# A change to a kernel

A Trainium2 kernel in raw Bass. Each change is traced through the code before it is run; then its result is given, and at the end why.

## The inputs

From the reference program:

~~~python
D_MODEL = 1024
BATCH = 1
SEQ = 256
DEPTH = 1
N_MIXERS = 2
RMS_EPS = 1e-6
GN_EPS = 1e-6
NEG_INF = -1e30
NSA_HEADS = 16
NSA_HEAD_DIM = 64
NSA_KV_GROUPS = 4
NSA_Q_PER_GROUP = NSA_HEADS // NSA_KV_GROUPS
NSA_WIDTH = NSA_HEADS * NSA_HEAD_DIM
NSA_KV_WIDTH = NSA_KV_GROUPS * NSA_HEAD_DIM
CMP_BLOCK = 32
CMP_STRIDE = 16
CMP_HIDDEN = 256
SLC_BLOCK = 64
SLC_TOPN = 16
SLC_Q_BLOCK = 32
WIN_SIZE = 512
WIN_Q_BLOCK = 128
FORCED_SCORE = 1e3
NSA_PROJ = NSA_WIDTH + 6 * NSA_KV_WIDTH + 3 * NSA_HEADS + 3 * NSA_WIDTH
REL_BUCKETS = 32
REL_MAX_DIST = 128
RET_HEADS = 4
RET_QK_DIM = 256
RET_V_DIM = 512
RET_QK_WIDTH = RET_HEADS * RET_QK_DIM
RET_WIDTH = RET_HEADS * RET_V_DIM
RET_CHUNK = 128
ROPE_BASE = 10000.0
RET_PROJ = 2 * RET_QK_WIDTH + 2 * RET_WIDTH
DEPTH_2 = 2
D_MIX = D_MODEL
SB_WIDTH = D_MIX // 2
CONV_WIDTH = D_MIX - SB_WIDTH
SB_HEAD_DIM = 64
SB_HEADS = SB_WIDTH // SB_HEAD_DIM
CONV_K = 3
Q_BLOCK = 128
D_FF = 7 * D_MODEL // 2
N_EXPERTS = 8
TOP_K = 2
def setup_inputs(seed=0):
    out = dict(first_inputs(seed))
    for name, value in second_inputs(seed + 1).items():
        if name != "x":
            out[name + "_2"] = value
    return out
def setup_inputs(seed=0):
    import zlib
    import numpy as np
    out = dict(_drawn_inputs(seed))
    spreads = {}
    factors = {'q_norm_g_2': 5.585,
     'k_norm_g_2': 4.736,
     'conv_b_2': 3.216,
     'attn_out_g_2': 2.892,
     'ple_norm_g_2': 81.075,
     'conv_out_g_2': 3.533,
     'ffn_norm_g_2': 4.069}
    for name, (base, spread) in spreads.items():
        noise = np.random.default_rng([zlib.crc32(name.encode()), seed]).standard_normal(out[name].shape)
        drawn = base * np.exp(spread * noise) if base else spread * noise
        out[name] = __import__('jax').numpy.asarray(drawn.astype(out[name].dtype))
    for name, factor in factors.items():
        out[name] = (out[name] * factor).astype(out[name].dtype)
    return out
~~~

## The kernel

This version passes the check below. Parts that the changes do not touch are left out, as marked.

~~~python
from contextlib import ExitStack
import numpy as np
import concourse.bass as bass
from concourse import mybir
F32 = mybir.dt.float32
F32R = mybir.dt.float32r
I32 = mybir.dt.int32
U32 = mybir.dt.uint32
ALU = mybir.AluOpType
ACT = mybir.ActivationFunctionType
AX = mybir.AxisListType.X
P = 128
S = 256
NT = S // P
D = 1024
KD = D // P
NB = 512
KU = 4
# ... lines 19 to 29 left out
FF = 3584
NFB = FF // NB
# ... lines 32 to 34 left out
SPL = 3
AHEAD = SPL - 1
UNITS_ROUND = 2 * NFB * 2 + FF // (KU * P) * 2
# ... lines 38 to 77 left out
    before = nsa + mix(0) + ffn("dense_w1_2", "dense_w3_2", "dense_w2_2") + ple(0) + mix(1)
    return before, ffn("moe_w1_2", "moe_w3_2", "moe_w2_2"), ple(1)
def first_unit_of():
    at, out = 0, {}
# ... lines 82 to 88 left out
def build(nc, t, out):
    U = first_unit_of()
    B = {}
# ... lines 92 to 95 left out
        B[name] = nblk
# ... lines 97 to 100 left out
    for name, n, units in (("kv_c", 1, 2), ("q", 2, 2), ("kv_s", 1, 2), ("kv_w", 1, 2), ("gate", 1, 1),
                           ("cmp", 2, 2), ("z", 6, 2), ("nsa_out", 2, 2), ("in0", 6, 2), ("o0", 4, 1),
                           ("ffn0", BLOCKS_ROUND, 2), ("in1", 6, 2), ("o1", 4, 1), ("ffn1", BLOCKS_ROUND, 2)):
# ... lines 104 to 109 left out
    before, per_round, after = weight_units()
    assert len(before) == U["ffn1"] and len(per_round) == UNITS_ROUND
    with ExitStack() as ctx:
        def sb(name, shape, dt=F32, scope=ctx):
            return scope.enter_context(nc.sbuf_tensor(name, shape, dt))
        def fill(name, used, scope=ctx):
            used = -(-used // 32) * 32
            if used % LINE:
                sb(name, [P, (LINE - used % LINE) // 4], scope=scope)
        fill("front", FRONT)
        raw = sb("raw", [P, RAW, KU * NB])
        whi = sb("whi", [P, SPL, KU * NB], F32R)
# ... lines 122 to 129 stand in the diff
            a, n = SMALL[name]
            return con[:, a:a + n]
        ident, ntri, nones, negm, stri, ones, place_ = (part("square")[:, i * P:(i + 1) * P] for i in range(7))
        keep = stri
        tril8, bdiag = part("tril"), part("diag")
        gains = part("gains").rearrange("p (i k) -> p i k", k=KD)
        ogain = part("ogain").rearrange("p (i k) -> p i k", k=KD)
        qkg = part("qkg").rearrange("p (i j) -> p i j", j=2)
        convw = part("convw").rearrange("p (i k j) -> p i k j", i=2, j=4)
        rw = part("rw").rearrange("p (k e) -> p k e", e=NE)
# ... lines 140 to 203 left out
        with ExitStack() as ff:
            gt = sb("gt", [P, NT, NB], scope=ff)
            ht = sb("ht", [P, NT, NB], scope=ff)
# ... lines 207 to 244 left out
        ps = ctx.enter_context(nc.psum_tensor("ps", [P, 8, NB], F32))
# ... lines 246 to 249 left out
        def sem(name, each_round=0):
            per[name] = each_round
            return ctx.enter_context(nc.semaphore(name))
        unit_loaded = [sem(f"unit_loaded{s}", 16 * UNITS_ROUND // RAW) for s in range(RAW)]
        high_done, low_done, half_used = (sem(n, 2 * UNITS_ROUND) for n in ("high_done", "low_done", "half_used"))
        banks_free = [sem(f"banks_free{i}", BLOCKS_ROUND // 2) for i in range(2)]
        hidden_turned, hidden_high, hidden_low = (
# ... lines 257 to 262 stand in the diff
        rows_cleared = sem("rows_cleared")
        rows_ready = sem("rows_ready")
        dispatched = sem("dispatched")
        rows_stored = [sem(f"rows_stored{half}", 16) for half in range(2)]
        xin_loaded = sem("xin_loaded", 16)
# ... lines 268 to 310 left out
        h_ready = sem("h_ready")
        first_gain_loaded = sem("first_gain_loaded")
        factor_diag_done = sem("factor_diag_done")
        factor_spread = sem("factor_spread")
        factor_copied = sem("factor_copied")
# ... lines 316 to 378 left out
        class Prog:
            def __init__(self):
                self.r, self.n, self.split, self.post = None, 0, 0, False
            def at(self, semaphore, n):
                k = per[semaphore.name]
                return n if self.r is None or not k else self.r * k + n
            def through(self, b):
                end = block_end[b] if not (self.post and b >= B["ple1"]) else U["ple1"] + last_ple_end[b - B["ple1"]]
                return self.at(half_used, 2 * end)
            def freed(self, b):
                count = len([x for x in range(b % 2, b + 1, 2) if x not in z_blocks])
                return self.at(banks_free[b % 2], count)
# ... lines 391 to 401 stand in the diff
        def turned(k, half, q):
            return 4 * (k - 1) + 2 * half + q + 1
        def normed(k, half, q):
            return 4 * (k - (k > 5)) + 2 * half + q + 1
        def tiles(half, q):
# ... lines 407 to 409 left out
        def mix_tile(j):
            return (j + KU) % KD
        def factor(T):
            return st[:, 8 + T:9 + T]
        def unit_columns(v, post):
            if (v >= U["ffn1"]) != post:
                return KU * NB if v >= U["o1"] else before[v][2] * before[v][4]
            _, _, nk, _, n = after[v - U["ffn1"]] if post else before[v]
            return nk * n
# ... lines 419 to 422 left out
        def _(sp):
            g = Prog()
            sp.dma_start(part("first"), t["small"][:, 0:FIRST]).then_inc(first_gain_loaded, 16)
# ... lines 426 to 428 left out
            def load(u, unit, e=None):
                n = unit[2] * unit[4]
                s = u % RAW
                if u >= RAW:
                    sp.wait_ge(low_done, g.at(low_done, 2 * (u - RAW + 1)))
# ... lines 434 to 440 left out
            def store(half, n, semaphore):
                sp.wait_ge(y_copied, g.at(y_copied, half + 1))
                sp.dma_start(y_dram[half][bass.ds(n, 1)].rearrange("a p n -> p (a n)"),
                             yo[:, half * NB:(half + 1) * NB]).then_inc(semaphore, 16)
            def round_loads(r, e):
                g.r = r
                for j, unit in enumerate(per_round):
# ... lines 448 to 451 left out
                    if j == 2 * NFB:
                        sp.wait_ge(dispatched, 64)
                        sp.wait_ge(gathered, g.at(gathered, 2))
                        sp.dma_start(xin[:], tokens_dram[bass.ds(r + 1, 1)].rearrange("a p d -> p (a d)"))\
                            .then_inc(xin_loaded, 16)
                for half in range(2):
                    sp.wait_ge(rows_stored[half], g.at(rows_stored[half], 16))
# ... lines 459 to 483 left out
        def _(pool):
            def small(semaphore, dst, src):
                pool.dma_start(dst, src).then_inc(semaphore, 16)
# ... lines 487 to 521 left out
            def fetch(k, T, half, dst, semaphore):
# ... lines 523 to 539 left out
            pool.tensor_tensor(h[:], h[:], y_low[:], ALU.add).then_inc(low_added, 1)
# ... lines 541 to 545 left out
        def _(act):
            g = Prog()
            def step(ins):
                g.n += 1
                ins.then_inc(act_step, 1)
                act.wait_ge(act_step, g.n)
            AC = nc.scalar.activation
            def split_to(u, then=None):
                while g.split <= u:
                    v = g.split
                    n = unit_columns(v, g.post)
                    act.wait_ge(unit_loaded[v % RAW], g.at(unit_loaded[v % RAW], 16 * (v // RAW + 1)))
                    for half in range(2):
                        if v >= SPL:
                            last = half if unit_columns(v - SPL, g.post) == n else 1
                            act.wait_ge(half_used, g.at(half_used, 2 * (v - SPL) + last + 1))
# ... lines 562 to 564 left out
                        AC(whi[:, v % SPL, c], raw[:, v % RAW, c], ACT.Copy).then_inc(high_done, 1)
# ... lines 566 to 579 left out
            def start_router(u):
# ... lines 581 to 584 left out
                AC(p_high_1[:], pt_in[:], ACT.Copy).then_inc(ph_done, 1)
                split_to(u + 1)
                for half in range(2):
                    b = B["o1"] + 2 + half
                    c = slice(half * NB, (half + 1) * NB)
                    for T in range(NT):
                        if half and T == 0:
                            act.wait_ge(h_row, 1)
                        else:
                            act.wait_ge(banks_free[b % 2], g.freed(b))
# ... lines 595 to 620 left out
            def flat(x):
                return x.rearrange("p a n -> p (a n)")
            def evac(b, dst, src=None, func=ACT.Copy):
                act.wait_ge(half_used, g.through(b))
                AC(dst, both(b) if src is None else src, func).then_inc(banks_free[b % 2], 1)
            def evac_scaled(b, k, dst, n=NB, func=ACT.Copy):
                act.wait_ge(half_used, g.through(b))
# ... lines 628 to 644 left out
            AC(revb[:], ps[0:NH, 4, 0:LREV], ACT.Copy).then_inc(rev_ready, 1)
            split_to(U["q"] + 1)
            b = B["kv_c"]
            act.wait_ge(half_used, g.through(b))
# ... lines 649 to 658 left out
            AC(xwh[:], xw[:], ACT.Copy).then_inc(window_high, 1)
            for i in range(2):
                split_to(U["kv_s"] + 2 * i + 3)
                b = B["kv_s"] + i
                act.wait_ge(half_used, g.through(b))
# ... lines 664 to 669 left out
                if i == 0:
                    act.wait_ge(q_turned, 1)
                    AC(flat(qT[:]), flat(ps[:, 4:8, :]), ACT.Copy).then_inc(qT_done, 1)
# ... lines 673 to 676 left out
            AC(kT[:].rearrange("p a g n -> p (a g n)"), flat(ps[:, 4:8, :]), ACT.Copy).then_inc(kT_done, 1)
# ... lines 678 to 685 left out
            def z_silu(n):
                b = B["z"] + n
                act.wait_ge(half_used, g.through(b))
# ... lines 689 to 696 left out
            def att(i):
# ... lines 698 to 700 left out
                nk = (T + 1) * P
                act.wait_ge(logits_done, i + 1)
                for r in range(RG):
                    ins = AC(sg[:, i % 2, r, 0:nk], sg[:, i % 2, r, 0:nk], ACT.Exp, scale=SC,
                             bias=ast_[:, i, 1, r:r + 1], accum_out=ast_[:, i, 2, r:r + 1])
                ins.then_inc(exp_done, 1)
            for kind, i in NSA_ORDER:
                if kind == "a":
                    att(i)
                elif kind == "s":
                    z_silu(i)
                elif kind == "z" and i % 2 == 0:
# ... lines 713 to 719 stand in the diff
                b = B["nsa_out"] + i
                c = slice(i * NB, (i + 1) * NB)
                split_to(U["in0"] + i)
                if i:
                    AC(st[:, 22:23], epst[:, 0:1], ACT.Sqrt)
                if i:
                    act.wait_ge(post_squares, 2)
                act.wait_ge(half_used, g.through(b))
                for T in range(NT):
                    o = (18 if i else 4) + T
                    if T:
                        act.wait_ge(post_product, i + 1)
                    ins = AC(zt[:, T, :], ps[:, pair(b) + T, :], ACT.Square, accum_out=st[:, o:o + 1])
                    ins.then_inc(post_squares, 1)
            act.wait_ge(post_squares, 4)
            act.wait_ge(post_summed, 1)
# ... lines 736 to 752 stand in the diff
            def expert(last_extra):
                ub, bb, fb = U["ffn1"], B["ffn1"], NFB
                def turn(f):
                    act.wait_ge(hidden_turned, g.at(hidden_turned, f + 1))
                    AC(mTh[:, f * KU:(f + 1) * KU, :], ps[:, 6 + f % 2, :].rearrange("p (k n) -> p k n", k=KU),
                       ACT.Copy).then_inc(hidden_high, 1)
                for f in range(NFB):
                    b = bb + 2 * f
                    split_to(ub + 4 * f + 1 + AHEAD)
                    act.wait_ge(half_used, g.through(b))
                    act.wait_ge(banks_free[(b - 1) % 2], g.freed(b - 1))
                    AC(gt[:, 0, :], ps[:, pair(b), :], ACT.Silu).then_inc(banks_free[b % 2], 1)
# ... lines 765 to 767 left out
                split_to(ub + 4 * NFB + 1 + AHEAD)
                turn(NFB - 1)
                split_to(ub + 4 * NFB + 5 + AHEAD)
                last_extra()
                def copy_result(half):
                    act.wait_ge(rows_stored[half], g.at(rows_stored[half], 16))
                    act.wait_ge(half_used, g.at(half_used, 2 * (U["ffn1"] + UNITS_ROUND - 1 + half)))
                    AC(yo[:, half * NB:(half + 1) * NB], ps[:, 4 + half, :], ACT.Copy).then_inc(y_copied, 1)
                split_to(ub + UNITS_ROUND - 1 + AHEAD, lambda: copy_result(0))
                copy_result(1)
            def mix(i):
# ... lines 779 to 785 left out
                for j in range(2):
                    split_to(iu + 2 * j + 1 + AHEAD)
                    evac_scaled(ib + j, 3 * i + 1, qk[:, j])
                    if j == 0:
                        act.wait_ge(factor_spread, 2 * i + 1)
                        AC(factor_cols, ps[:, 4, 0:S], ACT.Copy).then_inc(factor_copied, 1)
# ... lines 792 to 800 left out
                def log_part(hb):
# ... lines 802 to 807 left out
                    AC(spa[:], spa[:], ACT.Ln, bias=ones[:, 0:1]).then_inc(ln_done, 1)
# ... lines 809 to 821 left out
                act.wait_ge(banks_free[(ib + 5) % 2], g.freed(ib + 5))
# ... lines 823 to 847 left out
            def ple():
                ub, bb = U["ple0"], B["ple0"]
                start(3, ub)
                act.wait_ge(p_loaded, 16)
                AC(ptTh[:], pt_in[:], ACT.Copy).then_inc(ph_done, 1)
# ... lines 853 to 857 left out
            def last_ple():
                ub, bb = U["ple1"], B["ple1"]
# ... lines 860 to 870 left out
                for T in range(NT):
                    act.wait_ge(gate_row, T + 1)
                    AC(pg[:, 1, T], ps[:, pair(b) + T, :], ACT.Sigmoid, scale=factor(T)).then_inc(gate_row_made, 1)
# ... lines 874 to 884 left out
            def split_gathered(n):
                for half in range(2):
                    act.wait_ge(gathered, g.at(gathered, 2 * n + half + 1))
# ... lines 888 to 902 left out
        def _(dve):
            g = Prog()
            def step(ins):
                g.n += 1
                ins.then_inc(dve_step, 1)
                dve.wait_ge(dve_step, g.n)
            V = nc.vector
            def split_to(u):
                while g.split <= u:
                    v = g.split
                    n = unit_columns(v, g.post)
                    for half in range(2):
                        dve.wait_ge(high_done, g.at(high_done, 2 * v + half + 1))
                        c = slice(half * n // 2, (half + 1) * n // 2)
                        V.tensor_tensor(wlo[:, v % SPL, c], raw[:, v % RAW, c], whi[:, v % SPL, c].bitcast(F32),
                                        ALU.subtract).then_inc(low_done, 1)
# ... lines 919 to 1024 left out
            def att(i):
                if i < 16:
                    T, half = (i // 2) % 2, (i // 4) % 2
                    grp = 2 * half + i % 2
                    nk = (T + 1) * P
# ... lines 1030 to 1032 left out
                    for r in range(RG):
                        hh = grp * RG + r
                        bank = 4 + 2 * (i % 2) + r % 2
# ... lines 1036 to 1066 left out
            def z_product(n):
# ... lines 1068 to 1073 left out
                else:
                    step(V.tensor_tensor(ob[:, :, c], zt[:], ob[:, :, c], ALU.mult))
                    V.tensor_tensor(y[:, :, c], y[:, :, c], ob[:, :, c], ALU.add).then_inc(z_used, 1)
# ... lines 1077 to 1080 left out
            for kind, i in NSA_ORDER:
                if kind == "a":
                    att(i)
                elif kind == "y":
                    z_product(i)
                elif kind == "z" and i % 2 == 0:
# ... lines 1087 to 1095 stand in the diff
            for i in range(2):
                b = B["nsa_out"] + i
                c = slice(i * NB, (i + 1) * NB)
                split_to(U["in0"] + i)
                dve.wait_ge(half_used, g.through(b))
                for T in (1, 0):
                    if T == 0:
                        dve.wait_ge(post_squares, 2 * i + 1)
                    V.tensor_tensor(ob[:, T, c], ps[:, pair(b) + T, :], postg[:, c], ALU.mult)\
                        .then_inc(post_product if T else banks_free[b % 2], 1)
                if i == 0:
                    dve.wait_ge(post_squares, 2)
                    V.tensor_scalar(st[:, 4:6], st[:, 4:6], 1.0 / D, EPS, ALU.mult, ALU.add).then_inc(post_summed, 1)
            dve.wait_ge(post_product, 2)
            for b in (B["nsa_out"], B["nsa_out"] + 1):
                dve.wait_ge(banks_free[b % 2], g.freed(b))
            dve.wait_ge(post_root, 1)
            step(V.reciprocal(st[:, 10:12], st[:, 6:8]))
            for half in range(2):
                for q in range(2):
                    c = slice((half * KU + 2 * q) * P, (half * KU + 2 * q + 2) * P)
                    for T in range(NT):
                        ins = V.scalar_tensor_tensor(out=h[:, T, c], in0=ob[:, T, c], scalar=st[:, 10 + T:11 + T],
                                                     in1=h[:, T, c], op0=ALU.mult, op1=ALU.add)
                    ins.then_inc(h_ready, 1)
            def dense():
                ub, bb = U["ffn0"], B["ffn0"]
# ... lines 1123 to 1130 stand in the diff
                                    hTh[:, f * KU:(f + 1) * KU, :].bitcast(F32), ALU.subtract).then_inc(hidden_low, 1)
                for f in range(NFB):
                    split_to(ub + 4 * f + 1 + AHEAD)
                    b = bb + 2 * f
# ... lines 1135 to 1141 stand in the diff
                    b += 1
                    dve.wait_ge(gate_made, f + 1)
# ... lines 1144 to 1151 stand in the diff
                split_to(ub + UNITS_ROUND - 1)
                for j in range(2):
# ... lines 1154 to 1160 stand in the diff
                        turned_low(3, 0)
            def expert(extra):
                ub, bb = U["ffn1"], B["ffn1"]
                def turn(f):
                    dve.wait_ge(hidden_high, g.at(hidden_high, NFB + f + 1))
                    k = slice(f * KU, (f + 1) * KU)
                    V.tensor_tensor(mTl[:, k, :], ps[:, 6 + f % 2, :].rearrange("p (k n) -> p k n", k=KU),
                                    mTh[:, k, :].bitcast(F32), ALU.subtract).then_inc(hidden_low, 1)
                for f in range(NFB):
                    b = bb + 2 * f + 1
                    split_to(ub + 4 * f + 3 + AHEAD)
                    dve.wait_ge(half_used, g.through(b))
                    dve.wait_ge(banks_free[(b - 1) % 2], g.freed(b - 1))
                    V.tensor_tensor(ht[:, 0, :], gt[:, 0, :], ps[:, pair(b), :], ALU.mult)\
                        .then_inc(banks_free[b % 2], 1)
                    if f < NFB - 1:
                        split_to(ub + 4 * (f + 1) + 1 + AHEAD)
                        turn(f)
                split_to(ub + 4 * NFB + 1 + AHEAD)
                turn(NFB - 1)
                split_to(ub + 4 * NFB + 5 + AHEAD)
                extra()
                split_to(ub + UNITS_ROUND - 1 + AHEAD)
            def spread_factor(k, diagonal):
# ... lines 1185 to 1187 left out
                ins.then_inc(factor_diag_done, 1)
            def mix(i):
# ... lines 1190 to 1201 left out
                for j in range(2):
                    split_to(iu + 2 * j + 1 + AHEAD)
                    dve.wait_ge(banks_free[(ib + j) % 2], g.freed(ib + j))
# ... lines 1205 to 1219 left out
                dve.wait_ge(factor_copied, 2 * i + 1)
                step(V.tensor_tensor(factor_squares, factor_cols, factor_cols, ALU.mult))
                dve.wait_ge(banks_free[(ib + 3) % 2], g.freed(ib + 3))
# ... lines 1223 to 1239 left out
                dve.wait_ge(banks_free[(ib + 3) % 2], g.freed(ib + 3))
                dve.wait_ge(half_used, g.through(b))
# ... lines 1242 to 1244 left out
                dve.wait_ge(banks_free[b % 2], g.freed(b))
# ... lines 1246 to 1258 left out
                dve.wait_ge(half_used, g.through(b))
# ... lines 1260 to 1272 left out
                def add_part(b):
                    j = (b - B[f"o{i}"]) % 2
                    dve.wait_ge(half_used, g.through(b))
                    for T in range(NT):
                        c = slice(j * NB, (j + 1) * NB)
                        ins = V.scalar_tensor_tensor(out=h[:, T, c], in0=ps[:, pair(b) + T, :],
                                                     scalar=st[:, 28 + T:29 + T], in1=h[:, T, c], op0=ALU.mult,
                                                     op1=ALU.add)
                        if T == 0 and b == B["o1"] + 3:
                            ins.then_inc(h_row, 1)
                    ins.then_inc(banks_free[b % 2], 1)
# ... lines 1284 to 1286 left out
                V.tensor_copy(st[:, 24:26], ps[:, pair(B[f"o{i}"] + 1), 0:NT]).then_inc(conv_sums_copied, 1)
# ... lines 1288 to 1301 left out
                dve.wait_ge(banks_free[(B[f"o{i}"]) % 2], g.freed(B[f"o{i}"]))
                dve.wait_ge(banks_free[(B[f"o{i}"] + 1) % 2], g.freed(B[f"o{i}"] + 1))
# ... lines 1304 to 1321 left out
            def ple():
                ub, bb = U["ple0"], B["ple0"]
# ... lines 1324 to 1330 left out
                for j in range(2):
                    b = bb + 2 * j + 1
                    dve.wait_ge(banks_free[(b - 1) % 2], g.freed(b - 1))
                    dve.wait_ge(half_used, g.through(b))
# ... lines 1335 to 1338 left out
                    dve.wait_ge(banks_free[b % 2], g.freed(b))
                    c = slice(j * NB, (j + 1) * NB)
                    V.tensor_tensor(h[:, :, c], h[:, :, c], pm[:, 0], ALU.add).then_inc(h_half, 1)
# ... lines 1342 to 1352 left out
            def last_ple():
                ub, bb = U["ple1"], B["ple1"]
# ... lines 1355 to 1365 left out
                dve.wait_ge(banks_free[b % 2], g.freed(b))
                step(V.tensor_tensor(pm[:, 0], pm[:, 0], pg[:, 0], ALU.mult))
                V.tensor_tensor(h[:, :, 0:NB], h[:, :, 0:NB], pm[:, 0], ALU.add).then_inc(h_half, 1)
                for T in range(NT):
                    dve.wait_ge(gate_row_made, T + 1)
                    step(V.tensor_tensor(pm[:, 1, T], pm[:, 1, T], pg[:, 1, T], ALU.mult))
                    V.tensor_tensor(h[:, T, NB:D], h[:, T, NB:D], pm[:, 1, T], ALU.add).then_inc(h_last, 1)
# ... lines 1373 to 1460 left out
        def _(pe):
# ... lines 1462 to 1465 left out
            def split_view(u, nk, n):
                s = u % SPL
                return (whi[:, s, 0:nk * n].rearrange("p (k n) -> p k n", k=nk),
                        wlo[:, s, 0:nk * n].rearrange("p (k n) -> p k n", k=nk))
            def products(u, nk, n, hi, lo, k0, outs, first, last, middle=None, halves=(0, 1), norm=None):
                wh, wl = split_view(u, nk, n)
                for half in halves:
                    if half and middle:
                        middle()
                    ks = range(half * nk // 2, (half + 1) * nk // 2)
# ... lines 1476 to 1504 left out
            def block(u, b, hi, lo, kt=KD, n=NB, nt=NT, units=None, norm=None, between=None):
                bank = pair(b)
# ... lines 1507 to 1515 left out
            def start_block(b):
                back = b - 2 if b - 2 not in z_blocks else B["z"] - (2 if (b - B["z"]) % 2 == 0 else 1)
                if back >= 0:
                    pe.wait_ge(banks_free[back % 2], g.freed(back))
# ... lines 1520 to 1525 left out
            def turn_rows(k, half):
                if k in (2, 5):
# ... lines 1528 to 1530 left out
                    else:
                        pe.wait_ge(banks_free[b % 2], g.freed(b))
                elif k == 3:
                    pe.wait_ge(h_ready, 4 + half + 1)
# ... lines 1535 to 1543 left out
                for j, T in pairs:
                    if (k, half, j, T) == (5, 1, KU, 1):
                        pe.wait_ge(banks_free[b % 2], g.freed(b))
                    if k == 1 and j % 2 == 0 and T == 0:
                        pe.wait_ge(h_ready, j // 2 + 1)
# ... lines 1549 to 1563 left out
            pe.wait_ge(banks_free[(B["kv_c"]) % 2], g.freed(B["kv_c"]))
# ... lines 1565 to 1574 left out
            pe.wait_ge(banks_free[(B["q"]) % 2], g.freed(B["q"]))
            pe.wait_ge(banks_free[(B["q"] + 1) % 2], g.freed(B["q"] + 1))
# ... lines 1577 to 1580 left out
            pe.wait_ge(banks_free[(B["kv_s"]) % 2], g.freed(B["kv_s"]))
            pe.wait_ge(banks_free[(B["kv_w"]) % 2], g.freed(B["kv_w"]))
# ... lines 1583 to 1594 left out
            pe.wait_ge(banks_free[(B["cmp"]) % 2], g.freed(B["cmp"]))
            pe.wait_ge(banks_free[(B["cmp"] + 1) % 2], g.freed(B["cmp"] + 1))
# ... lines 1597 to 1645 left out
            def att(i):
# ... lines 1647 to 1660 left out
                if i < 16:
                    T, half, br = (i // 2) % 2, (i // 4) % 2, i // 8
                    grp = 2 * half + i % 2
                    nk = (T + 1) * P
# ... lines 1665 to 1706 left out
            def unit_T(u, b, v, norm=None):
                if v == 0:
                    start_block(b)
                wh, wl = split_view(u, KU, NB)
                for half in range(2):
                    if norm is not None and v == 0 and half:
                        turn_rows(norm, 1)
                    ks = range(half * KU // 2, (half + 1) * KU // 2)
                    pe.wait_ge(high_done, g.at(high_done, 2 * u + half + 1))
                    if norm is not None:
                        pe.wait_ge(xh_done, normed(norm, v, half))
                        for k in ks:
                            kk = v * KU + k
# ... lines 1720 to 1723 left out
                        pe.wait_ge(low_done, g.at(low_done, 2 * u + half + 1))
                        for k in ks:
                            kk = v * KU + k
                            for c in range(4):
                                o = ps[:, pair(b) + c // 2, (c % 2) * S:(c % 2 + 1) * S]
                                mm(o, wl[:, k, c * P:(c + 1) * P], xh[:, kk, :], start=False, stop=False,
                                   skip_group_check=True)
                        pe.wait_ge(xl_done, normed(norm, v, half))
                        for k in ks:
                            kk = v * KU + k
                            for c in range(4):
                                o = ps[:, pair(b) + c // 2, (c % 2) * S:(c % 2 + 1) * S]
                                ins = mm(o, wh[:, k, c * P:(c + 1) * P], xl[:, kk, :], start=False,
                                         stop=kk == KD - 1, skip_group_check=True)
                        ins.then_inc(half_used, 1)
                        continue
                    for k in ks:
                        kk = v * KU + k
                        for c in range(4):
                            o = ps[:, pair(b) + c // 2, (c % 2) * S:(c % 2 + 1) * S]
                            w_ = wh[:, k, c * P:(c + 1) * P]
                            mm(o, w_, xh[:, kk, :], start=kk == 0 and c % 2 == 0, stop=False, skip_group_check=True)
                            mm(o, w_, xl[:, kk, :], start=False, stop=False, skip_group_check=True)
                    pe.wait_ge(low_done, g.at(low_done, 2 * u + half + 1))
                    for k in ks:
                        kk = v * KU + k
                        for c in range(4):
                            o = ps[:, pair(b) + c // 2, (c % 2) * S:(c % 2 + 1) * S]
# ... lines 1752 to 1773 stand in the diff
                ub, bb = U["ffn1"], B["ffn1"]
                def turn_hidden(f):
                    pe.wait_ge(banks_free[(bb + 2 * f + 1) % 2], g.freed(bb + 2 * f + 1))
                    if f >= 2:
                        pe.wait_ge(hidden_low, g.at(hidden_low, NFB + f - 1))
                    for k in range(KU):
                        ins = turn(ps[:, 6 + f % 2, k * P:(k + 1) * P], ht[:, 0, k * P:(k + 1) * P])
                    ins.then_inc(hidden_turned, 1)
                def second_half():
                    pe.wait_ge(gather_low, g.at(gather_low, 2))
                for f in range(NFB):
                    block(ub + 4 * f, bb + 2 * f, *x, nt=1, between=second_half if f == 0 else None)
                    if f:
                        turn_hidden(f - 1)
                    block(ub + 4 * f + 2, bb + 2 * f + 1, *x, nt=1)
                u, nk = ub + 4 * NFB, FF // P
                for k0 in range(0, nk, KU):
                    if k0 == 0:
                        pe.wait_ge(hidden_low, g.at(hidden_low, 2 * NFB - 1))
                        pe.wait_ge(y_copied, g.at(y_copied, 2))
                    if k0 == KU:
                        turn_hidden(NFB - 1)
                    if k0 == 3 * KU:
                        extra()
                    if k0 == nk - KU:
                        pe.wait_ge(hidden_low, g.at(hidden_low, 2 * NFB))
# ... lines 1800 to 1802 left out
            def mix(i):
# ... lines 1804 to 1808 left out
                for j in range(3):
                    block(iu + 2 * j, ib + j, *X, norm=3 * i + 1 if j == 0 else None)
                    if j == 0:
                        pe.wait_ge(factor_diag_done, 2 * i + 1)
                        mm(ps[:, 4, 0:S], ones, factor_diag, start=True, stop=True).then_inc(factor_spread, 1)
                pe.wait_ge(qk_normed, 2 * i + 2)
                pe.wait_ge(factor_copied, 2 * i + 1)
# ... lines 1816 to 1832 left out
                def stick(hb):
                    pe.wait_ge(sp_done, 2 * i + hb + 1)
                    for a in range(4):
                        for o, w_, x in (((0, S), ntri, (0, S)), ((S, S + P), ntri, (S, S + P)),
                                         ((P, S), nones, (S, S + P)), ):
                            mm(ps[:, 4 + a, o[0]:o[1]], w_, spb[:, a, x[0]:x[1]], start=False, stop=False,
                               skip_group_check=True)
                        for c in (0, S):
                            ins = mm(ps[:, 4 + a, c:c + P], ident, negm, start=False, stop=c == S,
                                     skip_group_check=True)
# ... lines 1843 to 1870 left out
                unit_T(iu + 8, ib + 4, 0)
                unit_T(iu + 9, ib + 4, 1)
                unit_T(iu + 10, ib + 5, 0)
                stick(0)
                unit_T(iu + 11, ib + 5, 1)
# ... lines 1876 to 1878 left out
                sums(pair(B[f"o{i}"] + 1), KU)
# ... lines 1880 to 1887 left out
                project(2, (0,))
                pe.wait_ge(mix_squares, 2 * i + 2)
                pe.wait_ge(mixl_done, 2 * i + 2)
                sums(7, 0)
                project(2, (1,))
# ... lines 1893 to 1899 stand in the diff
                turn_rows(4, 0)
                block(ub + 5, bb + 3, tile_of(ptTh), tile_of(ptTl), kt=2)
            def keep_busy(n, u):
                for _ in range(n):
                    mm(ps[:, 5, :], order[:, 1, :], whi[:, u % SPL, 0:NB], start=True, stop=True)
            def last_ple():
                ub, bb = U["ple1"], B["ple1"]
                pe.wait_ge(pl_done, 2)
                for j in range(2):
                    block(ub + j, bb + j, tile_of(p_high_1), tile_of(p_low_1), kt=2)
                pe.wait_ge(high_done, g.at(high_done, 2 * (ub + 2) + 2))
                pe.wait_ge(y_copied, g.at(y_copied, 2))
                keep_busy(6, ub + 2)
                turn_rows(6, 0)
                block(ub + 2, bb + 2, *X, norm=6)
                b = bb + 3
                start_block(b)
                for T in range(NT):
                    o, rows = ps[:, pair(b) + T, :], slice(T * P, (T + 1) * P)
                    for u in (ub + 4, ub + 5):
                        wh, wl = split_view(u, KU, NB)
                        pe.wait_ge(high_done, g.at(high_done, 2 * u + 2))
                        for k in range(KU):
                            kk = (u - ub - 4) * KU + k
                            mm(o, xh[:, kk, rows], wh[:, k, :], start=kk == 0, stop=False)
                            mm(o, xl[:, kk, rows], wh[:, k, :], start=False, stop=False)
                        pe.wait_ge(low_done, g.at(low_done, 2 * u + 2))
                        for k in range(KU):
                            kk = (u - ub - 4) * KU + k
# ... lines 1929 to 1935 left out
            pe.wait_ge(high_done, 2 * U["ffn1"] + 2)
# ... lines 1937 to 1948 left out
            pe.wait_ge(banks_free[(B["o1"] + 2) % 2], g.freed(B["o1"] + 2))
            pe.wait_ge(banks_free[(B["o1"] + 3) % 2], g.freed(B["o1"] + 3))
# ... lines 1951 to 1957 left out
            def turn_tokens():
                pe.wait_ge(xin_loaded, g.at(xin_loaded, 16))
                pe.wait_ge(hidden_low, g.at(hidden_low, 2 * NFB))
# ... lines 1961 to 1976 left out
            with pe.Fori(0, rounds) as r:
                g.r = r
                pe.wait_ge(gather_low, g.at(gather_low, 1))
# ... lines 1980 to 2012 left out
def packed_weights(given):
    def unit(u):
        name, k0, nk, c0, n = u
# ... lines 2016 to 2018 left out
    before, per_round, after = weight_units()
# ... lines 2020 to 2024 left out
    for j, (name, k0, nk, c0, n) in enumerate(per_round):
# ... lines 2026 to 2089 left out
~~~

## The check

Each version is built for the chip and then run in the instruction-level simulator with its race detector on. The run must end, and the outputs must be finite and agree with the reference within bounds. A version can fail by a data race, a semaphore race, a deadlock, NaN or inf, wrong values, a read of memory that it has not written, or a refusal by the build. The simulator fills memory that was never written with NaN and refuses most reads of bytes that still belong to an earlier tile.

## Change 1, to the kernel above

~~~diff
--- before.py
+++ after.py
@@ -122,8 +122,8 @@
         wlo = sb("wlo", [P, SPL, KU * NB], F32R)
         h = sb("h", [P, NT, D])
         tok = sb("tok", [P, NT, D])
-        xh = sb("xh", [P, KD, S], F32R)
-        xl = sb("xl", [P, KD, S], F32R)
+        xx = sb("xx", [P, KD, 2, S], F32R)
+        xh, xl = xx[:, :, 0, :], xx[:, :, 1, :]
         con = sb("con", [P, SMALL_WORDS])
         fill("con_end", 4 * SMALL_WORDS)
         def part(name):
@@ -257,6 +257,9 @@
             sem(n, NFB) for n in ("hidden_turned", "hidden_high", "hidden_low"))
         act_step, dve_step = sem("act_step"), sem("dve_step")
         gate_made = sem("gate_made")
+        gate_scaled = sem("gate_scaled")
+        gate_part = sem("gate_part")
+        hidden_part = sem("hidden_part")
         hidden_made = sem("hidden_made")
         pick_done = sem("pick_done")
         zeros_set = sem("zeros_set")
@@ -391,11 +394,13 @@
         def pair(b):
             return 2 * (b % 2)
         dense_diag, dense_cols = tok[:, 0, 0:S], tok[:, 0, S:2 * S]
+        def wide(b):
+            return 4 * ((b - B["ffn0"]) % 2)
+        def dense_out(T, half):
+            return ps[:, 2 * half + T, :]
+        spread_place = ps[:, pair(B["ffn0"] + 1), 0:S]
         def turned_place(k, j):
-            if k == 3:
-                bank = 4 + j // KU + 2 * (j % KU // 2)
-            else:
-                bank = 4 + j // 2
+            bank = 4 + j // 2
             return ps[:, bank, (j % 2) * S:(j % 2 + 1) * S]
         def pv_place(j):
             return ps[:, 4 + 2 * j:6 + 2 * j, 3 * P:4 * P]
@@ -713,7 +718,8 @@
                     split_to(U["z"] + i // 2 + AHEAD)
             for half in range(2):
                 act.wait_ge(y_turned, half + 1)
-                AC(flat(xh[:, half * KU:(half + 1) * KU]), flat(ps[:, 4 + 2 * half:6 + 2 * half, :]), ACT.Copy)\
+                AC(xh[:, half * KU:(half + 1) * KU, :],
+                   ps[:, 4 + 2 * half:6 + 2 * half, :].rearrange("p b (k n) -> p (b k) n", n=S), ACT.Copy)\
                     .then_inc(yh_done, 1)
             split_to(U["nsa_out"] + 3)
             for i in range(2):
@@ -736,17 +742,26 @@
             for T in range(NT):
                 ins = AC(st[:, 6 + T:7 + T], st[:, 18 + T:19 + T], ACT.Sqrt, scale=1.0 / D, bias=st[:, 4 + T:5 + T])
             ins.then_inc(post_root, 1)
+            def copy_part(b, dst, free, n):
+                act.wait_ge(half_used, g.through(b))
+                if n:
+                    act.wait_ge(free, n)
+                return AC(dst[:].rearrange("p t n -> p (t n)").rearrange("p (k n) -> p k n", n=S),
+                          ps[:, wide(b):wide(b) + 4, S:2 * S], ACT.Copy)
             def dense():
                 ub, bb = U["ffn0"], B["ffn0"]
                 for f in range(NFB):
                     split_to(ub + 4 * f + 1 + AHEAD)
                     if f == 0:
                         act.wait_ge(factor_spread, 2)
-                        AC(dense_cols, ps[:, 4, 0:S], ACT.Copy).then_inc(factor_copied, 1)
+                        AC(dense_cols, spread_place, ACT.Copy).then_inc(factor_copied, 1)
                     b = bb + 2 * f
-                    act.wait_ge(banks_free[b % 2], g.freed(b))
+                    if f:
+                        copy_part(b, gt, hidden_made, f).then_inc(gate_part, 1)
+                    act.wait_ge(gate_scaled, f + 1)
                     AC(gt[:], gt[:], ACT.Silu).then_inc(gate_made, 1)
                     split_to(ub + 4 * f + 3 + AHEAD)
+                    copy_part(b + 1, ht, hidden_low, f).then_inc(hidden_part, 1)
                     act.wait_ge(hidden_made, f + 1)
                     AC(flat(hTh[:, f * KU:(f + 1) * KU, :]), flat(ht[:]), ACT.Copy).then_inc(hidden_high, 1)
                 split_to(ub + UNITS_ROUND - 1)
@@ -1087,9 +1102,9 @@
                     split_to(U["z"] + i // 2 + AHEAD)
             for half in range(2):
                 dve.wait_ge(yh_done, half + 1)
-                V.tensor_tensor(xl[:, half * KU:(half + 1) * KU].rearrange("p k n -> p (k n)"),
-                                ps[:, 4 + 2 * half:6 + 2 * half, :].rearrange("p b n -> p (b n)"),
-                                xh[:, half * KU:(half + 1) * KU].rearrange("p k n -> p (k n)").bitcast(F32),
+                V.tensor_tensor(xl[:, half * KU:(half + 1) * KU, :],
+                                ps[:, 4 + 2 * half:6 + 2 * half, :].rearrange("p b (k n) -> p (b k) n", n=S),
+                                xh[:, half * KU:(half + 1) * KU, :].bitcast(F32),
                                 ALU.subtract).then_inc(yl_done, 1)
             split_to(U["nsa_out"] + 3)
             dve.wait_ge(postg_loaded, 16)
@@ -1123,8 +1138,9 @@
                 cols = dense_cols.unsqueeze(1).broadcast_to([P, 4, S])
                 gate_, hidden = (x[:].rearrange("p t n -> p (t n)").rearrange("p (k n) -> p k n", n=S)
                                  for x in (gt, ht))
-                def product(b):
-                    return ps[:, pair(b):pair(b) + 2, :].rearrange("p b (k n) -> p (b k) n", n=S)
+                def add_part(b, dst, part, n):
+                    dve.wait_ge(part, n)
+                    return V.tensor_tensor(dst, ps[:, wide(b):wide(b) + 4, 0:S], dst, ALU.add)
                 def low(f):
                     dve.wait_ge(hidden_high, f + 1)
                     V.tensor_tensor(hTl[:, f * KU:(f + 1) * KU, :], hidden,
@@ -1135,7 +1151,13 @@
                     if f == 0:
                         dve.wait_ge(factor_copied, 2)
                     dve.wait_ge(half_used, g.through(b))
-                    V.tensor_tensor(gate_, product(b), cols, ALU.mult).then_inc(banks_free[b % 2], 1)
+                    if f == 0:
+                        V.tensor_copy(gate_, ps[:, pair(b):pair(b) + 2, :].rearrange("p b (k n) -> p (b k) n", n=S))\
+                            .then_inc(banks_free[b % 2], 1)
+                    else:
+                        add_part(b, gate_, gate_part, f).then_inc(banks_free[b % 2], 1)
+                    dve.wait_ge(banks_free[b % 2], g.freed(b))
+                    V.tensor_tensor(gate_, gate_, cols, ALU.mult).then_inc(gate_scaled, 1)
                     if f:
                         low(f - 1)
                     split_to(ub + 4 * f + 3 + AHEAD)
@@ -1144,8 +1166,9 @@
                     dve.wait_ge(half_used, g.through(b))
                     if f:
                         dve.wait_ge(hidden_low, f)
-                    V.tensor_tensor(hidden, product(b), gate_, ALU.mult).then_inc(banks_free[b % 2], 1)
+                    add_part(b, hidden, hidden_part, f + 1).then_inc(banks_free[b % 2], 1)
                     dve.wait_ge(banks_free[b % 2], g.freed(b))
+                    step(V.tensor_tensor(hidden, hidden, gate_, ALU.mult))
                     V.tensor_tensor(hidden, hidden, cols, ALU.mult).then_inc(hidden_made, 1)
                 split_to(ub + 4 * NFB + 1 + AHEAD)
                 low(NFB - 1)
@@ -1154,7 +1177,7 @@
                     dve.wait_ge(half_used, 2 * (U["ple0"] - 1 + j))
                     c = slice(j * NB, (j + 1) * NB)
                     for T in range(NT):
-                        ins = V.tensor_tensor(h[:, T, c], h[:, T, c], ps[:, 4 + 2 * T + j, :], ALU.add)
+                        ins = V.tensor_tensor(h[:, T, c], h[:, T, c], dense_out(T, j), ALU.add)
                     ins.then_inc(h_ready, 1)
                     if j == 0:
                         split_to(U["ple0"])
@@ -1752,22 +1775,48 @@
                             ins = mm(o, wl[:, k, c * P:(c + 1) * P], xh[:, kk, :], start=False,
                                      stop=kk == KD - 1, skip_group_check=True)
                     ins.then_inc(half_used, 1)
+            def wide_unit(u, b, v):
+                if v == 0:
+                    start_block(b)
+                wh, wl = split_view(u, KU, NB)
+                for half in range(2):
+                    ks = range(half * KU // 2, (half + 1) * KU // 2)
+                    pe.wait_ge(high_done, g.at(high_done, 2 * u + half + 1))
+                    for k in ks:
+                        kk = v * KU + k
+                        for c in range(4):
+                            mm(ps[:, wide(b) + c, :], wh[:, k, c * P:(c + 1) * P],
+                               xx[:, kk].rearrange("p a n -> p (a n)"), start=kk == 0, stop=False,
+                               skip_group_check=True)
+                    pe.wait_ge(low_done, g.at(low_done, 2 * u + half + 1))
+                    for k in ks:
+                        kk = v * KU + k
+                        for c in range(4):
+                            ins = mm(ps[:, wide(b) + c, 0:S], wl[:, k, c * P:(c + 1) * P], xh[:, kk, :], start=False,
+                                     stop=kk == KD - 1, skip_group_check=True)
+                    ins.then_inc(half_used, 1)
             def dense():
                 ub, bb = U["ffn0"], B["ffn0"]
-                for b in range(2 * NFB):
+                for v in range(2):
+                    unit_T(ub + v, bb, v, norm=2)
+                pe.wait_ge(factor_diag_done, 2)
+                pe.wait_ge(banks_free[(bb - 1) % 2], g.freed(bb - 1))
+                mm(spread_place, ones, dense_diag, start=True, stop=True).then_inc(factor_spread, 1)
+                for b in range(1, 2 * NFB):
+                    if b == 2:
+                        pe.wait_ge(factor_copied, 2)
                     for v in range(2):
-                        unit_T(ub + 2 * b + v, bb + b, v, norm=2 if b == 0 else None)
-                    if b == 0:
-                        pe.wait_ge(factor_diag_done, 2)
-                        mm(ps[:, 4, 0:S], ones, dense_diag, start=True, stop=True).then_inc(factor_spread, 1)
+                        wide_unit(ub + 2 * b + v, bb + b, v)
                 u, nk = ub + 4 * NFB, FF // P
-                pe.wait_ge(factor_copied, 2)
+                pe.wait_ge(banks_free[bb % 2], g.freed(bb + 2 * NFB - 2))
                 for k0 in range(0, nk, KU):
                     pe.wait_ge(hidden_low, k0 // KU + 1)
                     for half in range(2):
                         last = k0 == nk - KU and half == 1
+                        if last:
+                            pe.wait_ge(banks_free[(bb + 1) % 2], g.freed(bb + 2 * NFB - 1))
                         products(u, KU, NB, tile_of(hTh), tile_of(hTl), k0,
-                                 [ps[:, 4 + 2 * T + half, :] for T in range(NT)], k0 == 0, k0 == nk - KU,
+                                 [dense_out(T, half) for T in range(NT)], k0 == 0, k0 == nk - KU,
                                  (lambda: turn_rows(3, 0)) if last else None)
                         u += 1
             def expert(x, hx, extra):
@@ -1893,7 +1942,9 @@
                 project(3, middle=lambda: turn_rows(3 * i + 2, 0))
             def ple():
                 ub, bb = U["ple0"], B["ple0"]
+                pe.wait_ge(h_ready, 4 + 1)
                 block(ub, bb, *X, norm=3)
+                pe.wait_ge(h_ready, 4 + 2)
                 pe.wait_ge(pl_done, 1)
                 block(ub + 2, bb + 1, tile_of(ptTh), tile_of(ptTl), kt=2)
                 block(ub + 3, bb + 2, *X)
~~~

### Trace

1. Hunks in order.
- `xh`, `xl` become strided views of `xx` [P, KD, 2, S]; the size is unchanged.
- Three semaphores are added: `gate_scaled`, `gate_part`, `hidden_part`.
- New helpers: `wide(b)` (banks 0-3 or 4-7), `dense_out` (banks 0-3) and `spread_place`. `turned_place` loses its k==3 case.
- ACT and DVE `y` copies are written in 3-D form.
- ACT dense: `copy_part` moves columns S:2S of four banks into `gt` or `ht`.
- DVE dense: adds columns 0:S, then scales; the residual add reads `dense_out`.
- PE: `wide_unit`, a new dense loop, the down projection into banks 0-3, and two `h_ready` waits in `ple`.

2. Block numbers. The widths 1,2,1,1,1,2,6,2,6,4 sum to 26, so B["ffn0"]=26 if numbering starts at 0. Then pair(26)=0 (banks 0,1), and `spread_place` is bank 2, columns 0:256. wide(26)=0, wide(27)=4, wide(28)=0, wide(39)=4.

3. Views. `xx[:, kk]` is 2x256 contiguous words, so `rearrange("p a n -> p (a n)")` gives 512 columns, one bank of fp32 output. The `y` copies no longer merge k with n: `ps[:, 4:6, :]` as "p b (k n) -> p (b k) n" is [P,4,256], the same as `xh[:, 0:4, :]`. ACT and DVE may both read PSUM, and the outputs are SBUF. Other uses of `xh` lie partly in lines left out; nothing printed flattens the view.

4. Arithmetic. `wide_unit` puts wh·xh in 0:S and wh·xl in S:2S, then adds wl·xh to 0:S. Does `start` break this? It is set at kk==0 on the whole bank, once per bank c, before any narrow product. By the Trainium skill's PSUM page the first flag clears the bank's bits and the later ones accumulate. Columns S:2S never get `stop=True`, but that page says `last_mm` has no effect, and `skip_group_check=True` is given. `stick` similarly stops only at c==S. Sum of halves = the three old products. Chunk c lands at index c in `hidden`, as before.

5. First block. PE runs `unit_T(ub, 26, 0)` and `unit_T(ub+1, 26, 1)` into banks 0,1. It waits `factor_diag_done` 2 and `freed(25)`, so bank 2 is released by block 25's reader, then writes bank 2. ACT waits `factor_spread` 2, copies to `dense_cols`, and `factor_copied` becomes 2. DVE waits for that, copies banks 0,1 to `gate_`, increments `banks_free[0]`, waits `freed(26)`, scales, and `gate_scaled` becomes 1. ACT then runs Silu. That write-then-read on DVE has its wait.

6. Block 27 writes banks 4-7. Who last read them? The transposes of norm 2 were placed there. `unit_T` with norm waits `xh_done` and `xl_done` up to normed(2,1,1), so the splits are finished before PE moves on. The spread no longer touches bank 4. Closed, on the reading that `xl_done` follows the read of the turned bank, which lies in lines left out.

7. Block 28 writes banks 0-3. `if b == 2: pe.wait_ge(factor_copied, 2)` protects bank 2; `start_block(28)` waits `freed(26)` for banks 0,1; `freed(25)` was already met for banks 2,3. Later blocks reuse the same four banks as b-2, which `start_block` covers.

8. Do ACT and DVE collide in one bank? ACT copies S:2S, then increments `hidden_part` or `gate_part`; DVE waits on it in `add_part` before reading 0:S. ACT itself waits `half_used` through the block, so PE is done. DVE's increment of `banks_free` follows ACT's read, so PE's next write is ordered after both.

9. Buffer `gt`, f=1: ACT waits `hidden_made` 1, which comes after DVE's last multiply that reads `gate_`; it writes `gt`, and `gate_part`=1. DVE adds, waits `freed(28)`, scales; `gate_scaled`=2; Silu; `gate_made`=2. f=6: `hidden_made` 6, `gate_part` 6, `gate_scaled` 7. Buffer `ht`: at f=0 there is no earlier dense user, and ACT has waited `gate_scaled` 1 and PE's block 27. At f=1 ACT waits `hidden_low` 1, from `low(0)`, the last reader, which itself waited `hidden_high` 1. DVE's three passes over `hidden` are separated by `freed(b)` and by `step`.

10. Can the new waits form a ring? Take f=3. ACT splits up to ub+15, needing `half_used` of unit ub+12, whose high and low parts were split by ub+13 in f=2. PE's unit ub+12 needs `freed` of gate 2, already given. ACT then waits block 32 complete and `hidden_made` 3, already waited for in f=2. DVE adds, scales, runs `low(2)` on `hidden_high` 3, given at the end of ACT's f=2, then splits to ub+17 once ACT does. ACT's copy to `ht` waits `hidden_low` 3, given by that `low(2)` before DVE's second split. DVE's split needs ACT's split, which precedes ACT's copy. No ring. f=0 skips those waits, and f=6 has the same form.

11. Down projection. PE waits `freed(38)`, so gate 6 is read and banks 0-3 are free. Half 0 uses banks 0,1; half 1 uses banks 2,3. Before the last product it waits `freed(39)`, then `turn_rows(3, 0)` writes from bank 4 upward, banks 4,5 for tiles 0-3, free by that wait. Inside, it waits `h_ready` 5. DVE gives 5 after `half_used` 2*(U["ple0"]-1), met when unit U["ple0"]-2 finishes; that precedes the middle call, so no hang. DVE reads banks 0,1 while PE writes 2,3: disjoint.

12. `ple`. Block 40 writes banks 0,1, the residual's half 0 source: `h_ready` 5 is waited. Block 41 writes banks 2,3: `h_ready` 6 is waited, after DVE's half 1 read. The old code's sums were in banks 4-7. Norm 3's half 1 tiles go to banks 6,7, last read before `freed(39)`.

13. Constants: `hidden_low` and `hidden_high` are compared with raw f, but dense runs with g.r None, where `at` returns n. `factor_copied` still gives mix(1) its 3. The new names are defined before use.

14. Every new access has a wait. The riskiest is the reuse of banks 0-3 by the down projection and then by `ple`, closed by `pe.wait_ge(banks_free[bb % 2], g.freed(bb + 2 * NFB - 2))` and the two `h_ready` waits. The remaining doubt is unseen users of `xh` and `xl` as strided views, and of the k==3 placement. A pass is expected.

Verdict before the run: it passes the check (chance of passing: 83 in 100).

### Result

The version passed the check. It also gave the right result on a Trainium2 chip.

## Why change 1 passed

A near version failed with a data race:

~~~text
PsumBankConflict: PSUM bank conflict (core 0): PE WRITE(ps) and the earlier Activation READ(ps) both use PSUM bank 0, partitions 0-31, and nothing orders them: the earlier instruction is Activation instruction #290 and engine PE is only synchronized with Activation instructions through #286.
Prior Instruction I-1714 : ACT Activation wait:S[half_used]>=66 out=[dt.float32@ht_set:[[1024, 128], [1, 1024]]] in=[dt.float32@ps_set+256:[[4096, 128], [512, 4], [1, 256]], 0, 1, 0] func=ActivationFunctionType.Copy  update:S[hidden_part]++1
[cut]
~~~

From that version to this one:

~~~diff
--- before.py
+++ after.py
@@ -756,4 +756,5 @@
                         act.wait_ge(factor_spread, 2)
                         AC(dense_cols, spread_place, ACT.Copy).then_inc(factor_copied, 1)
+                    b = bb + 2 * f
                     if f:
                         copy_part(b, gt, hidden_made, f).then_inc(gate_part, 1)
~~~

The easiest break is the new ACT read of a block's four banks, shared with DVE, since PE overwrites them two blocks later. `b = bb + 2 * f` feeds both the wait and the address in `copy_part`. At f=0 with b=26, `copy_part(b + 1, ht, hidden_low, f)` waits for block 27 and reads banks 4-7. DVE's `add_part(b, hidden, hidden_part, f + 1)` waits for that copy before it raises `banks_free`, and `start_block` makes PE wait for that before block 29.

Without the line, `b` is the enclosing loop's last value, B["nsa_out"]+1 = 15. Then `b + 1` is 16, `wide(16)` is 0, and `g.through(16)` is 2*33 = 66. The message prints exactly `half_used]>=66` and `ps_set+256` with four steps of 512: columns 256-511 of banks 0-3. PE's wait before block 28 is for gate block 26, and DVE frees that without `hidden_part`. So nothing holds PE behind ACT #290; the PE write is likely block 28's first product, as the message does not name it. From f=1 the `gt` copy would also read banks 4-7 instead of 0-3 (not run).

The deciding rule is in the message and the Trainium skill's PSUM page: two engines on one bank and quadrant must be ordered.

The trace in hindsight. The forecast was right. Step 8 decided it: ACT reads after `half_used` through the block, and DVE frees the bank only after ACT's part is copied. Steps 7 and 11 extend this to the reuse of banks 0-3. The trace took b from the loop correctly, though it did not single out `b = bb + 2 * f` as what selects both wait and banks. Step 6 rested on left-out lines for `xl_done`; step 3 left other users of `xh` open, and step 12's block number 40 needs BLOCKS_ROUND, which is not printed. The pass settles those doubts for the simulator, and the chip run gave the right result.

To carry over. When a block index chooses both the semaphore count and the PSUM banks of a newly added reader, check where that index is bound in the nested function. Then follow that reader's completion into the count that frees the same banks.
